# Pooling mixer, gated FFN, sparse attention and top-2 mixture-of-experts trunk

A Trainium2 kernel in Tile, and a series of changes to it. Each change is traced through the code, then its result is given.

The kernel carries 256 tokens of width 1024 through a pooling mixer, a gated FFN, grouped attention with a compressed branch, and eight experts. Outside the expert products, most large matmuls split each fp32 operand into a high F32R part and a low remainder, and `mm3` sums three products in PSUM. `Units` streams the weights: `fetch` starts a sync-queue DMA and the high copy on scalar, `low` subtracts to form the low part, and `take` hands the pair to the matmuls in the order in which they were added, or by name for a named unit. Attention runs as eight calls of `step(k)`, which overlap the scores of one half-group with the weights of the previous one, while `apply` and `finish` fill and evacuate one PSUM bank per group. Tile pools with a fixed number of slots per tag, together with the recorded reads and writes of each tile, order the engines.

## The inputs

The reference program's inputs, by name, type and shape:

~~~text
x: float32 [1, 256, 1024]
ln_g: float32 [2, 2, 1024]
ln_b: float32 [2, 2, 1024]
pool_w: float32 [1, 4, 256, 256]
pool_scale: float32 [1, 1024]
nsa_w_in: float32 [1, 1024, 2608]
nsa_pe_k: float32 [1, 32, 64]
nsa_w1_k: float32 [1, 2048, 128]
nsa_w2_k: float32 [1, 128, 64]
nsa_pe_v: float32 [1, 32, 64]
nsa_w1_v: float32 [1, 2048, 128]
nsa_w2_v: float32 [1, 128, 64]
nsa_w_out: float32 [1, 1024, 1024]
ffn_w_gu: float32 [1, 1024, 5632]
ffn_w_down: float32 [1, 2816, 1024]
moe_router: float32 [1, 1024, 8]
moe_w_gu: float32 [1, 8, 1024, 7168]
moe_w_down: float32 [1, 8, 3584, 1024]
~~~

## The kernel

This version passes the check below. Parts that the changes do not touch are left out, as marked.

~~~python
import math
from contextlib import ExitStack
import numpy as np
import concourse.bass as bass
import concourse.tile as tile
from concourse import mybir
from concourse._compat import with_exitstack
F32 = mybir.dt.float32
F32R = mybir.dt.float32r
BF16 = mybir.dt.bfloat16
I32 = mybir.dt.int32
U32 = mybir.dt.uint32
AF = mybir.ActivationFunctionType
ALU = mybir.AluOpType
AX = mybir.AxisListType
P = 128
T = 256
D = 1024
KC = 8
NPOOL = 4
WINDOWS = (2, 4, 8, 16)
FF = 2816
NFC = FF // P
NH = 16
NG = 4
HD = 64
NE = 8
FE = 3584
SMALL = 64
EXT = 32
CAP = SMALL + EXT
NEG = -1.0e30
ALPHA = 4.0 ** 0.25
EPS = 1e-5
SCALE = 0.125
BIG = 1000.0
RS = 64 / 9
_COLS = {}
# ... lines 39 to 47 left out
_NCOL = _layout()
def constants():
# ... lines 50 to 73 left out
    put("ccos", np.tile(np.cos(cang), (4, 1)))
    put("csin", np.tile(np.sin(cang), (4, 1)))
# ... lines 76 to 89 left out
    A = np.zeros((P, 4, T), np.float32)
    B = np.zeros((P, 4, P), np.float32)
# ... lines 92 to 102 left out
class Units:
    def __init__(self, nc, hl):
        self.nc, self.hl = nc, hl
        self.specs, self.high, self.ready, self.kept, self.at = [], [], [], {}, 0
        self.once, self.raw, self.base = [], [], 0
    def add(self, src, n=2048, own=None, name=None, whole=False):
        self.specs.append((src, n, own, name, whole))
    def fetch(self, k=1):
        for _ in range(k):
            if self.at == len(self.specs):
                return
            src, n, own, name, whole = self.specs[self.at]
            i = self.at
            self.at += 1
            k = i - self.base
            if k < len(self.once):
                pool, tag = self.once[k]
            else:
                pool, tag = self.raw[(k - len(self.once)) % len(self.raw)]
            raw = pool.tile([P, 2048], F32, tag=tag, name=f"raw{i}")
            self.nc.sync.dma_start(raw[:, :n], src() if callable(src) else src)
            if whole:
                self.high.append((raw, None, raw, n, name))
                continue
            if own is None:
                H = self.hl.tile([P, 2048], F32R, tag="wh", name=f"wh{i}")
                L = self.hl.tile([P, 2048], F32R, tag="wl", name=f"wl{i}")
            else:
                H, L = own()
            self.nc.scalar.activation(H[:, :n], raw[:, :n], AF.Copy)
            self.high.append((H, L, raw, n, name))
    def low(self, k=1, pool=False):
        for _ in range(k):
            if not self.high:
                return
            H, L, raw, n, name = self.high.pop(0)
            if L is not None:
                eng = self.nc.gpsimd if pool else self.nc.vector
                eng.tensor_sub(L[:, :n], raw[:, :n], H[:, :n].bitcast(F32))
            if name is None:
                self.ready.append((H, L))
            else:
                self.kept[name] = (H, L)
    def ahead(self, k=1, pool=False):
        for _ in range(k):
            self.fetch()
            self.low(pool=pool)
            while self.at < len(self.specs) and self.specs[self.at][3] is not None:
                self.fetch()
                self.low()
    def take(self, name=None):
        return self.ready.pop(0) if name is None else self.kept.pop(name)
@with_exitstack
def hybrid_trunk(ctx: ExitStack, tc: tile.TileContext, a, out):
    nc = tc.nc
    PSUM = bass.MemoryType.PSUM
    ctx.enter_context(tc.manual_schedule())
    cp = ctx.enter_context(tc.tile_pool(name="cp", bufs=1))
    actp = ctx.enter_context(tc.tile_pool(name="actp", bufs=1))
    lnp = ctx.enter_context(tc.tile_pool(name="lnp", bufs=1))
    small = ctx.enter_context(tc.tile_pool(name="small", bufs=2))
    rp = ctx.enter_context(tc.tile_pool(name="rp", bufs=1))
    rawp = ctx.enter_context(tc.tile_pool(name="rawp", bufs=4))
    front = ctx.enter_context(ExitStack())
    nsa = ctx.enter_context(ExitStack())
    W = Units(nc, front.enter_context(tc.tile_pool(name="hlp", bufs=3)))
    W.raw = [(rawp, "raw")]
    nkeep = _COLS["upper"][0]
    keep = cp.tile([P, nkeep], F32, name="keep")
    ncst = _COLS["pool0"][0] - nkeep
    cst = front.enter_context(tc.tile_pool(name="cstp", bufs=1)).tile([P, ncst], F32, name="cst")
# ... lines 174 to 177 left out
    TS = [slice(t * P, (t + 1) * P) for t in range(2)]
    NS = [slice(n * 512, (n + 1) * 512) for n in range(2)]
    def row(src, i=0):
        return bass.AP(tensor=src.tensor, offset=src.offset + i * D, ap=[[0, P], [1, D]])
    def ln_load(i, eng):
        t = lnp.tile([P, 2, D], F32, tag="ln", name=f"ln{i}")
        eng.dma_start(t[:, 0, :], row(a["ln_g"], i))
        eng.dma_start(t[:, 1, :], row(a["ln_b"], i))
        return t[:, 0, :], t[:, 1, :]
    def mm3(outp, sH, sL, mH, mL, start, stop):
        nc.tensor.matmul(outp, sH, mH, start=start, stop=False)
        nc.tensor.matmul(outp, sL, mH, start=False, stop=False)
        nc.tensor.matmul(outp, sH, mL, start=False, stop=stop)
    class Norm:
        def __init__(self, r, x, fs, gb, dst, i):
            self.r, self.x, self.fs, self.gb, self.dst, self.i = r, x, fs, gb, dst, i
            self.stats = small.tile([P, 2, 6], F32, tag="stats", name=f"stats{i}")
            self.mv = small.tile([P, 2], F32, tag="mv", name=f"mv{i}")
            self.rstd = None
        def half(self, h):
            r, s = self.r, NS[h]
            if self.fs is not None:
# ... lines 200 to 205 left out
        def steps(self):
            i, mv = self.i, self.mv
            v = small.tile([P, 1], F32, tag="v", name=f"v{i}")
            y = [small.tile([P, 1], F32, tag=f"y{k}", name=f"y{k}_{i}") for k in range(3)]
            w = [small.tile([P, 1], F32, tag=f"w{k}", name=f"w{k}_{i}") for k in range(4)]
# ... lines 211 to 229 left out
        def final(self, h):
            s = NS[h]
            nc.vector.scalar_tensor_tensor(self.dst[:, s], self.r[:, s], self.rstd, self.gb[1][:, s], op0=ALU.mult,
                                           op1=ALU.add)
    def layer_norm(r, x, fs, gb, dst, i, after=None):
        n = Norm(r, x, fs, gb, dst, i)
        for h in range(2):
            n.half(h)
        n.scale({3: lambda: n.centre(0), 6: lambda: n.centre(1)})
        for h in range(2):
            n.final(h)
            if after is not None:
                after(h)
    def transposed(src, t, q, H, L, bank, later=False):
        for j in range(4):
            c = 4 * q + j
            nc.tensor.transpose(bank[:, j * P:(j + 1) * P], src[:, c * P:(c + 1) * P], ident)
        v = bank.rearrange("p (c n) -> p c n", n=P)
        hd = H[:, 4 * q:4 * q + 4, TS[t]]
        nc.scalar.activation(hd, v, AF.Copy)
        def low():
            nc.vector.tensor_sub(L[:, 4 * q:4 * q + 4, TS[t]], v, hd.bitcast(F32))
        if later:
            return low
        low()
    ND = NFC // 2
    LAST = 4
    def own(pool, *tags):
        return lambda: [pool().tile([P, 2048], F32R, tag=t, name=f"own{t}{W.at}", bufs=1) for t in tags]
# ... lines 259 to 303 left out
    with tc.tile_pool(name="psf", bufs=2, space=PSUM) as psf:
        def fbank(tag, name):
            return psf.tile([P, 512], F32, tag=tag, name=name, bufs={"tr": 2, "gu": 2, "acc": 4}[tag])
        x0 = actp.tile([P, 2, D], F32, tag="x", name="x0")
        x1 = actp.tile([P, 2, D], F32, tag="x1", name="x1")
        xH = actp.tile([P, KC, T], F32R, tag="xTH", name="xH0")
        xL = actp.tile([P, KC, T], F32R, tag="xTL", name="xL0")
        with tc.tile_pool(name="poolp", bufs=1) as pp:
            at = _COLS["pool0"][0]
            pc = pp.tile([P, 3, 4, P], F32, name="pc")
            pw = pp.tile([P, 4, 2, 256], F32, name="pw")
            scl = pp.tile([P, D], F32, name="scl")
            pT = pp.tile([P, KC, T], F32, name="pT")
            nc.sync.dma_start(x0[:, 0, :], a["x"][:, 0, :])
            nc.gpsimd.dma_start(scl, row(a["pool_scale"]))
            nc.sync.dma_start(pc[:, 0].rearrange("p g n -> p (g n)"), a["consts"][:, at:at + 512])
            for h in range(2):
                nc.sync.dma_start(pw[:, 2 * h:2 * h + 2].rearrange("p g c d -> p (g c d)"),
                                  a["pool_w"][:, h * 1024:(h + 1) * 1024])
            nc.sync.dma_start(x0[:, 1, :], a["x"][:, 1, :])
            nc.sync.dma_start(pc[:, 1:].rearrange("p k g n -> p (k g n)"), a["consts"][:, at + 512:])
            gb = ln_load(0, nc.sync)
            nc.sync.dma_start(keep, a["consts"][:, :nkeep])
            zero = pp.tile([P, 512], BF16, name="zero")
            nc.vector.memset(zero, 0.0)
            idle = fbank("gu", "idle")
            for _ in range(9):
                nc.tensor.matmul(idle, zero[:, :P], zero, start=True, stop=True)
            py = [[fbank("acc", f"py{t}{n}") for n in range(2)] for t in range(2)]
            def pooled(t, q):
                pq = fbank("gu" if t else "tr", f"pool{t}{q}")
                for j in range(4):
                    c = 4 * q + j
                    ch = slice(c * P, (c + 1) * P)
                    o = pq[:, j * P:(j + 1) * P]
                    nc.tensor.matmul(o, x0[:, 0, ch], pc[:, t, c // 2, :], start=True, stop=t == 0)
                    if t:
                        nc.tensor.matmul(o, x0[:, 1, ch], pc[:, 2, c // 2, :], start=False, stop=True)
                nc.scalar.copy(pT[:, 4 * q:4 * q + 4, TS[t]], pq.rearrange("p (c n) -> p c n", n=P))
            def mixed(t):
                for n in range(2):
                    for g in range(2):
                        for c in range(2):
                            nc.tensor.matmul(py[t][n][:, g * 256:(g + 1) * 256], pT[:, 4 * n + 2 * g + c, TS[t]],
                                             pw[:, 2 * n + g, c, :], start=c == 0, stop=c == 1)
# ... lines 349 to 356 left out
            mixed(1)
            W.fetch(1)
            lows = []
            for t in range(2):
                def flips(q, t=t):
                    lows.append(transposed(x1[:, t, :], t, q, xH, xL, fbank("gu" if t else "tr", f"pt0{t}{q}"), True))
                layer_norm(x1[:, t, :], x0[:, t, :], py[t], gb, x1[:, t, :], f"0{t}", flips)
                W.fetch(1)
            for z in lows:
                z()
            W.low(3)
        gb = ln_load(1, nc.gpsimd)
        nc.gpsimd.dma_start(cst, a["consts"][:, nkeep:_COLS["pool0"][0]])
        kp = nsa.enter_context(tc.tile_pool(name="nsak", bufs=1))
        with tc.tile_pool(name="ffnp", bufs=2) as fp:
            acc = []
            def gate_up(j, hH, hL, k):
                WH, WL = (w.rearrange("p (c u f) -> p c u f", c=KC, u=2) for w in W.take())
                if j == 0:
                    pg = [fbank("acc", "pg0"), fbank("acc", "pu0")]
                    for sz, mz in ((WH, xH), (WH, xL), (WL, xH)):
                        for u in range(2):
                            for c in range(KC):
                                nc.tensor.matmul(pg[u][:, :T], sz[:, c, u, :], mz[:, c, :], start=sz is WH and mz is xH
                                                 and c == 0, stop=sz is WL and c == KC - 1)
                    pg = [z[:, :T] for z in pg]
                else:
                    z = fbank("gu", f"pg{j}")
                    pg = [z[:, :T], z[:, T:]]
                    for u in range(2):
                        for c in range(KC):
                            mm3(pg[u], WH[:, c, u, :], WL[:, c, u, :], xH[:, c, :], xL[:, c, :], c == 0, c == KC - 1)
                s = fp.tile([P, T], F32, tag="sil", name=f"sil{j}")
# ... lines 390 to 394 left out
            def down(i, t, h, w):
                WH, WL = (z.rearrange("p (k n) -> p k n", k=2) for z in w)
# ... lines 397 to 401 left out
            for i in range(ND):
                hs[i] = [fp.tile([P, 2, T], F32R, tag=f"h{z}", name=f"h{z}{i}", bufs=LAST + 1) for z in "HL"]
# ... lines 404 to 412 left out
            x2 = actp.tile([P, 2, D], F32, tag="x", name="x2")
# ... lines 414 to 419 left out
            xH = actp.tile([P, KC, T], F32R, tag="xTH", name="xH1")
            xL = actp.tile([P, KC, T], F32R, tag="xTL", name="xL1")
# ... lines 422 to 431 left out
        identB = cp.tile([P, P], BF16, name="identB")
        causB = cp.tile([P, P], BF16, name="causB")
        identR = cp.tile([P, P], F32R, name="identR")
        onesB = cp.tile([P, P], BF16, name="onesB")
        upB = cp.tile([P, P], BF16, name="upB")
        nc.gpsimd.memset(onesB, 1.0)
        nc.scalar.activation(small.tile([P, 1], F32, tag="v", name="table"), ident[:, :1], AF.Exp)
# ... lines 439 to 442 left out
        def project(w, pu, t):
            WH, WL = (z.rearrange("p (c n) -> p c n", c=KC) for z in w)
            for c in range(KC):
                mm3(pu[:, t * 256:(t + 1) * 256], xH[:, c, TS[t]], xL[:, c, TS[t]], WH[:, c, :], WL[:, c, :],
                    c == 0, c == KC - 1)
# ... lines 448 to 456 left out
        npool = nsa.enter_context(tc.tile_pool(name="nsap", bufs=1))
        wp = nsa.enter_context(tc.tile_pool(name="nsaw", bufs=4, reuse_waits="tile"))
        cw = npool.tile([P, 2, 80], F32, name="cw")
        nc.gpsimd.dma_start(cw, a["nsa_cmp"])
        w1 = []
        for s in range(2):
            w = kp.tile([P, 16, P], F32, tag=f"o{s}", name=f"w1_{s}")
# ... lines 464 to 466 left out
        rt = lnp.tile([P, 4, 512], F32, tag="ln", name="rt")
        ropes = []
        def rope(pu):
            n = len(ropes) % 2
            ropes.append(n)
            t1, t2 = rt[:, 2 * n, :], rt[:, 2 * n + 1, :]
            nc.vector.tensor_mul(t1.rearrange("p (t h d) -> p t h d", t=2, d=32),
                                 pu.rearrange("p (t h d) -> p t h d", t=2, d=32),
                                 cos[:, :, None, :].to_broadcast([P, 2, 8, 32]))
            sb = sin[:, :, None, :].to_broadcast([P, 2, 4, 32])
            v, w, o = (z.rearrange("p (t h s d) -> p t h s d", t=2, s=2, d=32) for z in (pu, t2, t1))
            for s in range(2):
                nc.vector.tensor_mul(w[:, :, :, s, :], v[:, :, :, 1 - s, :], sb)
            nc.vector.tensor_sub(o[:, :, :, 0, :], o[:, :, :, 0, :], w[:, :, :, 0, :])
            nc.vector.tensor_add(o[:, :, :, 1, :], o[:, :, :, 1, :], w[:, :, :, 1, :])
            return t1.rearrange("p (a d) -> p a d", d=HD)
        def keys_high(b, q3):
            tag = "p1" if b else "hl"
            kH = wp.tile([P, 8, 2, HD], F32R, tag=tag, name=f"kH{b}", bufs=2)
            nc.scalar.activation(kH, q3[:, :, None, :].to_broadcast([P, 8, 2, HD]), AF.Copy)
            return kH
        def keys_low(b, q3, kH):
            tag = "p1" if b else "hl"
            kL = wp.tile([P, 8, 2, HD], F32R, tag=tag, name=f"kL{b}", bufs=2)
            nc.vector.tensor_sub(kL, q3[:, :, None, :].to_broadcast([P, 8, 2, HD]), kH.bitcast(F32))
            return kL
        def keys_flip(b, z, src, dst, tr):
            for t in range(2):
                pt = tr(f"kt{b}{t}{z}")
# ... lines 496 to 503 left out
        def queries_split(u, q3):
            hl = wp.tile([P, 8, 2, HD], F32R, tag="hl", name=f"hlq{u}", bufs=2)
            nc.scalar.activation(hl[:, :, 0, :], q3, AF.Copy)
            nc.vector.tensor_sub(hl[:, :, 1, :], q3, hl[:, :, 0, :].bitcast(F32))
            return hl
        def queries_flip(u, hl, tr):
            for t in range(2):
                pt = tr(f"qt{u}{t}")
                for i in range(4):
                    nc.tensor.transpose(pt[:, i * P:(i + 1) * P].bitcast(F32R),
                                        hl[:, 4 * t + i].rearrange("p s d -> p (s d)"), identR)
                dst = qT[u // 2][:, 4 * (u % 2):4 * (u % 2) + 4, TS[t]]
                nc.scalar.activation(dst, pt.rearrange("p (h n) -> p h n", h=4), AF.Copy)
        vv = npool.tile([P, 2, 2, NG, HD], F32, name="vv")
        def values_in(b, pu):
            nc.scalar.activation(vv[:, b].rearrange("p t g d -> p (t g d)"), pu, AF.Copy)
        def compress_in(s, pu):
            kd = wp.tile([P, 2, 4, 2, HD], F32, tag="hl", name=f"kd{s}", bufs=2)
            nc.scalar.activation(kd.rearrange("p t g s d -> p (t g) s d"),
                                 pu.rearrange("p (a d) -> p a d", d=HD)[:, :, None, :].to_broadcast([P, 8, 2, HD]),
                                 AF.Copy)
            return kd
        def tr(name):
            return fbank("tr", name)
        q3 = rope(pf[0])
# ... lines 529 to 533 left out
        gates = npool.tile([P, 2, NH, 3], F32, name="gates")
        WH, WL = (w[:, :384].rearrange("p (c n) -> p c n", c=KC) for w in W.take())
# ... lines 536 to 538 left out
        gT = wp.tile([48, T], F32, tag="e1", name="gT")
        kTH = kp.tile([P, 2, NG, T], F32R, tag="kTH", name="kTH")
        kTL = kp.tile([P, 2, NG, T], F32R, tag="kTL", name="kTL")
        qT = [kp.tile([P, 8, T], F32R, tag=f"qT{z}", name=f"qT{z}") for z in range(2)]
# ... lines 543 to 571 left out
    psn = nsa.enter_context(tc.tile_pool(name="psn", bufs=1, space=PSUM, reuse_waits="tile"))
    def bank(tag, name):
        return psn.tile([P, 512], F32, tag=tag, name=name, bufs={"S": 3, "T": 2, "O": 2, "A": 1}[tag])
    def tr(name):
        return bank("T", name)
    def unit(name, tag="A"):
        w = W.take()
        pu = bank(tag, name)
        for t in range(2):
            project(w, pu, t)
        return pu
    kcT = [wp.tile([P, 520], F32, tag="kc", name=f"kcT{s}", bufs=2) for s in range(2)]
    kcX = npool.tile([P, NG, 2, 16], F32R, name="kcX")
    vbd = npool.tile([P, 2, 4, P], F32, name="vbd")
    pcT = npool.tile([P, 2, T], F32, name="pcT")
    for s in range(2):
        nc.gpsimd.memset(kcT[s][:, 512:], 0.0)
    def compress_flip(s):
        for t in range(2):
            pt = bank("T", f"kct{s}{t}")
            for g in range(4):
                nc.tensor.transpose(pt[:, g * P:(g + 1) * P], kd[s][:, t, g].rearrange("p s d -> p (s d)"), ident)
            src = pt.rearrange("p (g n s) -> p g n s", g=4, s=2)
            dst = kcT[s][:, :512].rearrange("p (g n) -> p g n", g=4)[:, :, t * 64:(t + 1) * 64]
            nc.scalar.copy(dst[0:64], src[0:64, :, :, 0])
            nc.vector.tensor_copy(dst[64:128], src[64:128, :, :, 1])
    h1 = {}
    stack = npool.tile([P, 64], F32, name="stack")
    even = npool.tile([P, 64], F32, name="even")
    nc.gpsimd.tensor_add(stack, ident[:, :64], ident[:, 64:])
    nc.gpsimd.tensor_scalar(stack, stack, 0.5, None, op0=ALU.mult)
    nc.gpsimd.memset(even, 1.0 / 64)
    def hidden(s):
        ph = bank("O", f"ph{s}")
        k = kcT[s]
        for j in range(16):
            win = bass.AP(tensor=k.tensor, offset=k.offset + j, ap=[list(k.ap[0]), [8, 64]])
            r = slice(j % 2 * 64, j % 2 * 64 + 64)
            nc.tensor.matmul(ph[r, :P], win, w1[s][:, j, :], start=j < 2, stop=j > 13)
        for j in range(16):
            r = slice(j % 4 * 32, j % 4 * 32 + 32)
            nc.tensor.matmul(ph[r, P:2 * P], cw[:, s, j:j + 1].to_broadcast([P, 32]), w1[s][:, j, :],
                             start=j < 4, stop=j > 11)
        hs = wp.tile([P, 2 * P], F32, tag="e1", name=f"hs{s}")
        nc.scalar.copy(hs, ph[:, :2 * P])
        return ph, hs
    def silu_part(s, h):
        ph, hs = h
        nc.tensor.matmul(ph[:, 256:320], hs[:, :P], stack, start=True, stop=False)
        nc.tensor.matmul(ph[:, 256:320], hs[:, P:], even, start=False, stop=True)
        th = wp.tile([P, 64], F32, tag="e1", name=f"th{s}")
        nc.scalar.activation(th, ph[:, 256:320], AF.Tanh)
        return th
    def silu_rest(s, h, th):
        h1[s] = wp.tile([P, 64], F32, tag="e1", name=f"h1{s}")
        nc.vector.scalar_tensor_tensor(h1[s], th, 1.0, h[0][:, 256:320], op0=ALU.add, op1=ALU.mult)
    def silu(s, h):
        silu_rest(s, h, silu_part(s, h))
    def second(s):
        pk = bank("T" if s else "S", f"pkc{s}")
        nc.tensor.matmul(pk[:64, :64], h1[s], cw[:, s, 16:], start=True, stop=True)
        kv = wp.tile([64, HD], F32, tag="e1", name=f"kv{s}")
        nc.vector.tensor_copy(kv, pk[:64, :64])
        return kv
    def ckeys(kc):
        t1 = wp.tile([64, 2, 32], F32, tag="e1", name="ct1")
        t2 = wp.tile([64, 2, 32], F32, tag="e1", name="ct2")
# ... lines 639 to 644 left out
        kh = wp.tile([64, 2, 2, HD], F32R, tag="e1", name="kh")
# ... lines 646 to 649 left out
    def ckeys_flip(kh):
        pt = bank("T", "pkcT")
        for z in range(2):
            nc.tensor.transpose(pt[:, z * 64:(z + 1) * 64].bitcast(F32R), kh[:, z].rearrange("p s d -> p (s d)"),
                                identR[:64, :64])
        nc.vector.tensor_copy(kcX.rearrange("p g z n -> p z g n"), pt[:, :P].rearrange("p (z g n) -> p z g n", z=2, g=4))
    def cvalues_spread(vc):
        rep = C("rep", 64).rearrange("p (G r) -> p G r", G=2)
        pr = bank("T", "prep")
        for G in range(2):
            nc.tensor.matmul(pr[:, G * 64:(G + 1) * 64], rep[:, G, :], vc, start=True, stop=True)
        for G in range(2):
            nc.vector.tensor_mul(vbd[:, G].rearrange("p c (s d) -> p (c s) d", s=2),
                                 pr[:, None, G * 64:(G + 1) * 64].to_broadcast([P, 8, HD]),
                                 C("bd")[:, :, None].to_broadcast([P, 8, HD]))
    def cscores(G):
        pc = bank("T", f"pc{G}")
        for t in range(2):
            for i in range(8):
                nc.tensor.matmul(pc[:, (8 * t + i) * 32:(8 * t + i + 1) * 32], qT[G][:, i, TS[t]],
                                 kcX[:, (8 * G + i) // 4].rearrange("p z n -> p (z n)"), start=True, stop=True)
        return pc
    def cmasked(G, pc):
        sc = wp.tile([P, 2, 8, 16], F32, tag="e1", name=f"sc{G}")
        s3 = sc.rearrange("p t h n -> p (t h) n")
        mk = C("maskc").rearrange("p (t n) -> p t n", t=2)[:, :, None, :].to_broadcast([P, 2, 8, 16])
        p4 = pc.rearrange("p (t h z n) -> p t h z n", t=2, z=2, n=16)
        nc.vector.tensor_add(sc, p4[:, :, :, 0, :], mk)
        nc.vector.tensor_add(sc, p4[:, :, :, 1, :], sc)
        return sc
    def cweights(G, sc):
        s3 = sc.rearrange("p t h n -> p (t h) n")
        mx = wp.tile([P, 16], F32, tag="e0", name=f"cmx{G}", bufs=12)
        nc.vector.reduce_max(mx, s3, axis=AX.X)
        nc.vector.tensor_sub(s3, s3, mx[:, :, None].to_broadcast([P, 16, 16]))
        nc.scalar.activation(sc, sc, AF.Exp, scale=SCALE)
    def cnormal(G, sc):
        s3 = sc.rearrange("p t h n -> p (t h) n")
        sm = wp.tile([P, 2, 8], F32, tag="e0", name=f"csm{G}", bufs=12)
        nc.vector.reduce_sum(sm.rearrange("p t h -> p (t h)"), s3, axis=AX.X)
        nc.vector.reciprocal(sm, sm)
        nc.vector.tensor_mul(sm, sm, gates[:, :, 8 * G:8 * G + 8, 0])
        nc.vector.tensor_mul(sm, sm, C("anyc")[:, :, None].to_broadcast([P, 2, 8]))
        nc.vector.tensor_mul(s3, s3, sm.rearrange("p t h -> p (t h)")[:, :, None].to_broadcast([P, 16, 16]))
    def cflip(G, sc):
        pt = bank("T", f"pct{G}")
        for t in range(2):
            nc.tensor.transpose(pt[:, TS[t]], sc[:, t].rearrange("p h n -> p (h n)"), ident)
        nc.vector.tensor_copy(pcT[:, G, :], pt[:, :T])
    st = {}
    def scores(k):
        g, j = divmod(k, 2)
        z = st[k] = {n: wp.tile([P, 8], F32, tag="e0", name=f"{n}{k}", bufs=12) for n in ("mx", "nm", "sm", "f")}
        z["p0"] = wp.tile([P, 4, P], F32, tag="p0", name=f"p0{k}", bufs=2)
        z["p1"] = wp.tile([P, 4, T], F32, tag="p1", name=f"p1{k}", bufs=2)
# ... lines 705 to 714 left out
    def maxima(k, part):
        z = st[k]
        K = T if part else P
# ... lines 718 to 720 left out
    def exps(k, part):
        z = st[k]
        K = T if part else P
        for n in range(2 if part else 4):
            i = 2 * (part - 1) + n if part else n
            c = 4 + i if part else i
            nc.scalar.activation(z["p1"][:, i, :] if part else z["p0"][:, i, :], z["s", part][:, n * K:(n + 1) * K],
                                 AF.Exp, bias=z["nm"][:, c:c + 1], scale=SCALE, accum_out=z["sm"][:, c:c + 1])
# ... lines 729 to 744 left out
    wx = actp.tile([P, 4, 512], F32, tag="x1", name="wx")
    wx2 = npool.tile([P, 2, 512], F32, name="wx2")
    nw = []
    def flip(k, part, eng):
# ... lines 749 to 763 left out
        else:
            nc.scalar.copy(w, pt)
    po = {}
    def apply(g):
        po[g] = bank("O", f"po{g}")
        o = [po[g][j * 64:(j + 1) * 64, :] for j in range(2)]
        for part in range(2):
            for j in range(2):
                nc.tensor.matmul(o[j], vv[:, part, 0, g, :], st[2 * g + j]["w", part], start=part == 0, stop=False)
        for b in range(2):
            for j in range(2):
                nc.tensor.matmul(o[j].rearrange("p (c q) -> p c q", c=2)[:, :, P:], vv[:, b, 1, g, :],
                                 st[2 * g + j]["w", 2][:, b * T:(b + 1) * T].rearrange("p (c q) -> p c q", c=2),
                                 start=False, stop=False)
    oo = {}
    def finish(g):
        if g == 0:
            for z in range(2):
                oo[z] = kp.tile([P, KC, T], F32R, tag=f"o{z}", name=f"o{'HL'[z]}")
        for ch in range(2):
            c = 2 * g + ch
            nc.tensor.matmul(po[g][:, ch * T:(ch + 1) * T], vbd[:, c // 4, c % 4, :], pcT[:, c // 4, :],
                             start=False, stop=ch == 1)
        ov = po[g].rearrange("p (c q) -> p c q", c=2)
        s = slice(2 * g, 2 * g + 2)
        nc.scalar.activation(oo[0][:, s, :], ov, AF.Copy)
        nc.vector.tensor_sub(oo[1][:, s, :], ov, oo[0][:, s, :].bitcast(F32))
    wt = []
    def wout(u, t, n):
        WH, WL = (z.rearrange("p (k n) -> p k n", k=2) for z in wt[u])
        for k in range(2):
            c = 2 * u + k
            mm3(acc[t, n], oo[0][:, c, TS[t]], oo[1][:, c, TS[t]], WH[:, k, NS[n]], WL[:, k, NS[n]],
                c == 0, c == KC - 1)
    def step(k, fetch=True, first=None, then=None, between=None, ends=()):
        more = k + 1 < 8
        if more:
            scores(k + 1)
        weigh(k)
        if first is not None:
            first()
        if k and k % 2 == 0:
            apply(k // 2 - 1)
        for g in ends:
            finish(g)
        flip(k, 0, nc.vector)
        flip(k, 1, nc.scalar)
        if more:
            maxima(k + 1, 0)
        flip(k, 2, nc.scalar)
        if then is not None:
            then()
        if fetch:
            W.fetch(1)
        if more:
            exps(k + 1, 0)
            for part in (1, 2):
                maxima(k + 1, part)
                exps(k + 1, part)
        return between() if between is not None else None
    wgb = rp.tile([P, KC, 2, NE], F32, name="wgb")
    lsum = rp.tile([P, 2, NE], F32, name="lsum")
    gbc = wp.tile([P, 2, KC], F32, tag="e1", name="gbc")
    ones = rp.tile([P, 1], F32, name="ones")
    wr = wp.tile([P, KC, NE], F32, tag="e1", name="wr")
# ... lines 829 to 833 left out
    wgs = npool.tile([P, 4, 2, NE], F32, name="wgs")
# ... lines 835 to 849 left out
    W.low(1)
    W.fetch(1)
    hl = queries_split(1, rope(pu))
    compress_flip(0)
    pu = unit("pvc", "O")
    kd[1] = compress_in(1, pu)
    step(0, False, between=lambda: [compress_flip(1), W.low(1)])
    queries_flip(1, hl, tr)
    ph = hidden(0)
    def first_step():
        W.low(1)
        return unit("pq2")
    pu = step(1, first=lambda: silu(0, ph), between=first_step)
    kh = ckeys(second(0))
    def second_step():
        ckeys_flip(kh)
        hl = queries_split(2, rope(pu))
        W.low(1)
        return hl
    hl = step(2, between=second_step)
    ph = hidden(1)
    sc = cmasked(0, cscores(0))
    half = silu_part(1, ph)
    queries_flip(2, hl, tr)
    def third_step():
        w = W.take()
        pu = bank("A", "pq3")
        project(w, pu, 0)
        kv = second(1)
        project(w, pu, 1)
        cnormal(0, sc)
        cflip(0, sc)
        cvalues_spread(kv)
        W.low(1)
        return pu
    pu = step(3, first=lambda: silu_rest(1, ph, half), then=lambda: cweights(0, sc), between=third_step)
    def fourth_step():
        hl = queries_split(3, rope(pu))
        W.low(1)
        W.fetch(1)
        return hl
    hl = step(4, between=fourth_step, ends=(0, 1))
    gb = ln_load(2, nc.gpsimd)
    wt.append(W.take())
    acc[0, 0] = bank("A", "out00")
    wout(0, 0, 0)
    router_sums()
    queries_flip(3, hl, tr)
    wt.append(W.take())
    def fifth_step():
        wout(1, 0, 0)
        sc = cmasked(1, cscores(1))
        W.low(1)
        return sc
    sc = step(5, False, between=fifth_step)
    step(6, False, then=lambda: cweights(1, sc))
    wt.append(W.take())
    wt.append(W.take("wo3"))
    acc[0, 1] = bank("S", "out01")
    for u in range(2):
        wout(u, 0, 1)
    def last_step():
        for n in range(2):
            acc[1, n] = bank("S", f"out1{n}")
        for u in range(2):
            wout(u, 1, 0)
        finish(2)
    step(7, False, lambda: cnormal(1, sc), lambda: cflip(1, sc), last_step)
    apply(3)
    finish(3)
    for u in range(2):
        wout(u, 1, 1)
# ... lines 922 to 924 left out
    comb = rp.tile([P, 2, NE], F32, name="comb")
    slot = rp.tile([P, 2, NE], F32, name="slot")
    flag = rp.tile([P, 1], I32, name="flag")
    most = rp.tile([P, 1], F32, name="most")
    cnt = rp.tile([P, NE], F32, name="cnt")
    rank = rp.tile([P, NE], F32, name="rank")
    perm = rp.tile([P, NE, NE], F32, name="perm")
    part = rp.tile([P, 2, NE, NE], F32, name="part")
    slotP = rp.tile([P, 2, NE], F32, name="slotP")
    combP = rp.tile([P, 2, NE], F32, name="combP")
    orderI = rp.tile([P, NE], I32, name="orderI")
    m8 = rp.tile([P, 2, 8], F32, name="m8")
    i8 = rp.tile([P, 2, 8], U32, name="i8")
    fi = rp.tile([P, 2, 2], F32, name="fi")
    lo = rp.tile([P, 2, NE], F32, name="lo")
    oh = rp.tile([P, 2, 2, NE], F32, name="oh")
    sel = rp.tile([P, 2, NE], BF16, name="sel")
    w2 = rp.tile([P, 2, 2], F32, name="w2")
    x3 = actp.tile([P, 2, D], F32, tag="x1", name="x3")
    xT = kp.tile([P, KC, T], F32, tag="kTL", name="x3T")
# ... lines 945 to 967 left out
    xsH = actp.tile([P, 2, D], F32R, tag="xTH", name="xsH")
    xsL = actp.tile([P, 2, D], F32R, tag="xTL", name="xsL")
# ... lines 970 to 1002 left out
    for z, m in zip(route(1), mids):
        z()
        if m is not None:
            m()
    pr = bank("S", "prank")
    nc.tensor.matmul(pr[:, 0:8], upB, sel[:, 0, :], start=True, stop=True)
    nc.tensor.matmul(pr[:, 8:16], onesB, sel[:, 0, :], start=True, stop=False)
    nc.tensor.matmul(pr[:, 8:16], upB, sel[:, 1, :], start=False, stop=True)
    nc.tensor.matmul(pr[:, 16:24], onesB, sel[:, 0, :], start=True, stop=False)
    nc.tensor.matmul(pr[:, 16:24], onesB, sel[:, 1, :], start=False, stop=True)
    nc.vector.scalar_tensor_tensor(slot.rearrange("p t e -> p (t e)"), sel.rearrange("p t e -> p (t e)"), -BIG,
                                   pr[:, 0:16], op0=ALU.mult, op1=ALU.add)
    nc.vector.tensor_copy(cnt, pr[:, 16:24])
    W.low(1, pool=True)
    nsa.close()
    front.close()
    ps = ctx.enter_context(tc.tile_pool(name="ps", bufs=2, space=PSUM, reuse_waits="tile"))
    def psum(tag, name):
        return ps.tile([P, 512], F32, tag=tag, name=name, bufs={"A": 4, "B": 2, "C": 2}[tag])
    experts = ctx.enter_context(ExitStack())
    def pool(name, n=1):
        return experts.enter_context(tc.tile_pool(name=name, bufs=n, reuse_waits="tile"))
    mh = [pool(f"mrawh{k}") for k in range(6)]
    dp, m1, m1x, m1b, m1c, mp, m2 = [pool(name, n) for name, n in (
        ("moed", 1), ("mraw1", 1), ("mraw1x", 1), ("mraw1b", 2), ("mraw1c", 2), ("moep", 1), ("mraw2", 3))]
    def r(pool, n=1, tag="raw"):
        return [(pool, tag)] * n
    W.once = r(m1) + r(m1b, 2) + r(m2, 3) + [(mh[k], "raw") for k in (2, 5, 1, 4, 0, 3)] + r(m1c, 2) + r(m1x) + [(actp, "x")] + \
# ... lines 1031 to 1033 left out
    def onehot(p):
        dd = dp.tile([P, ncst], F32R, tag="moed", name=f"dd{p}")[:, :640].rearrange("p (t s) -> p t s", t=2)
# ... lines 1036 to 1043 left out
        return dd
    def gather(p, dd, xe, cs, tag="C"):
        pt = psum(tag, f"ga{p}{cs[0]}")
        lo, hi = (96, 192) if p == 0 else (96, 256) if p + 1 < NE else (192, 256)
# ... lines 1048 to 1059 left out
    def slots(p):
        return [mp.tile([P, KC, n], F32, tag=f"xe{n}", name=f"xe{n}_{p}") for n in (CAP, SMALL)]
    def back(p, dd):
        dt_ = mp.tile([P, 3, 2, P], F32R, tag="dt", name=f"dt{p}", bufs=2)
# ... lines 1064 to 1117 left out
    def table():
        nc.scalar.activation(small.tile([P, 1], F32, tag="v", name="table2"), ident[:, :1], AF.Silu)
# ... lines 1120 to 1123 left out
    fill = [table, weights, order, placed, scaled]
    def step():
        W.ahead()
        if fill:
            fill.pop(0)()
    def runs(p, i, each, n, main, rest):
        ws = [W.take()[0] for _ in range(len(each) // n)]
        for part_ in (main,) if p % 2 else (rest, main) if i % 2 else (main, rest):
            for k, (c, at) in enumerate(each):
                part_(ws[k // n], c, at)
    def gate_up_e(p, G, xe):
        nb, nu = (2, 8) if G < 3 else (1, 4)
        pa = [psum("A", f"m{p}{G}{b}") for b in range(nb)]
        px = None if p % 2 else psum("A", f"m{p}{G}x")
        def main(w, c, at):
            xs = xe[1][:, c, :] if p % 2 else xe[0][:, c, EXT:]
            for b in range(nb):
                for g in range(2):
                    i = (nb + b if g == 0 else b) * 512 + at
                    nc.tensor.matmul(pa[b][g * SMALL:(g + 1) * SMALL, :], xs, w[:, i:i + 512],
                                     start=c == 0, stop=c == KC - 1)
        def rest(w, c, at):
            n = 256 * nb
            for k in range(4):
# ... lines 1148 to 1150 left out
        k = 1 if p % 2 else 2
        for u in range(0, nu, k):
            runs(p, u // k, [(c, at) for v in range(u, u + k) for c, at in
                             [(v * (8 // nu) + i, i * 1024) for i in range(8 // nu)]], 8 // nu, main, rest)
            for v in range(u, u + k):
                if v < nu - 1:
                    step()
        h = mp.tile([P, 1024], F32, tag="h", name=f"h{p}{G}")
        for b in range(nb):
            s = h[:SMALL, b * 512:(b + 1) * 512]
            nc.scalar.activation(s, pa[b][SMALL:, :], AF.Silu)
            nc.vector.tensor_mul(s, s, pa[b][:SMALL, :])
        if px is not None:
# ... lines 1164 to 1168 left out
    def flip_e(p, G, h):
        nj = 8 if G < 3 else 4
        hT = mp.tile([P, 8, CAP], F32, tag="hT", name=f"hT{p}{G}", bufs=2)
# ... lines 1172 to 1183 left out
    def down_e(p, G, hT, pd):
        last = p == NE - 1 and G == 3
        def main(w, j, at):
            for n in range(2):
                nc.tensor.matmul(pd[0][n * SMALL:(n + 1) * SMALL, :], hT[:, j, EXT:], w[:, at + n * 512:at + (n + 1) * 512],
                                 start=G == 0 and j == 0, stop=G == 3 and j == 3)
        def rest(w, j, at):
            for n in range(2):
                k = 2 * (1 - n) + j % 2
                nc.tensor.matmul(pd[1][k * EXT:(k + 1) * EXT, :], hT[:, j, :EXT], w[:, at + n * 512:at + (n + 1) * 512],
                                 start=G == 0 and j < 2, stop=G == 3 and j > 1)
        if last:
            groups = [[(0, 0), (1, 1024)], [(2, 0)], [(3, 0)]]
        else:
            k = 2 if p % 2 else 4
            groups = [[(j, j % 2 * 1024) for j in range(i, i + k)] for i in range(0, 8 if G < 3 else 4, k)]
        for i, each in enumerate(groups):
            n = min(2, len(each))
            runs(p, i, each, n, main, rest)
            for _ in range(len(each) // n):
                step()
    def combine(p, pd, dt_):
        y = actp.tile([P, 2, 2, 512], F32R, tag="x", name=f"y{p}")
        if p % 2:
            froms = [(slice(0, P), 0, pd[0])]
        else:
            lower, upper = slice(0, SMALL), slice(SMALL, P)
# ... lines 1211 to 1214 left out
        def piece(t, ns):
            pts = [psum("C", f"cb{p}{t}{n}") for n in ns]
            for z in range(2):
                for n, pt in zip(ns, pts):
                    if p % 2:
                        r = slice(n * SMALL, (n + 1) * SMALL)
                        nc.tensor.matmul(pt, dt_[r, 2, t, :], y[r, z, 0, :], start=z == 0, stop=z == 1)
                    else:
                        nc.tensor.matmul(pt, dt_[:, n, t, :], y[:, z, n, :], start=z == 0, stop=z == 1)
            for n, pt in zip(ns, pts):
                nc.vector.scalar_tensor_tensor(yacc[:, t, NS[n]], pt, (combP if p else comb)[:, t, p:p + 1],
                                               yacc[:, t, NS[n]], op0=ALU.mult, op1=ALU.add)
        return [lambda t=t, ns=ns: piece(t, ns) for t in range(2) for ns in (((0, 1),) if p % 2 else ((0,), (1,)))]
    late = None
    for p in range(NE):
        for G in range(4):
            turn = p % 2 == 0 and p + 1 < NE
            h = gate_up_e(p, G, xe)
            if turn and G == 2:
# ... lines 1234 to 1255 left out
            if G == 0:
                pd = [psum("B", f"pd{p}{n}") for n in range(1 if p % 2 else 2)]
            def late(p=p, G=G, hT=hT, pd=pd, dt_=dt_):
                down_e(p, G, hT["z"], pd)
                return combine(p, pd, dt_) if G == 3 and p + 1 < NE else []
# ... lines 1261 to 1265 left out
    y = actp.tile([P, 2, D], F32, tag="x", name="ylast")
# ... lines 1267 to 1282 left out
    with tc.If(most_reg > 0):
        with tc.tile_pool(name="ovp", bufs=1) as op_, tc.tile_pool(name="oraw", bufs=4) as oraw:
            combO = op_.tile([P, 2, NE], F32, name="combO")
# ... lines 1286 to 1288 left out
            for e, first in [(e, f) for e in range(NE) for f in ((SMALL,) if e % 2 else (CAP, CAP + P))]:
                dd = op_.tile([P, 2, P], F32R, tag="dd", name=f"odd{e}{first}")
                dt_ = op_.tile([P, 2, P], F32, tag="dt", name=f"odt{e}{first}")
                xe = op_.tile([P, KC, P], F32, tag="xe", name=f"oxe{e}{first}")
# ... lines 1293 to 1308 left out
                for G in range(4):
                    nb, nu = (2, 8) if G < 3 else (1, 4)
                    pa = [psum("A", f"om{e}{first}{G}{b}") for b in range(2 * nb)]
                    for u in range(nu):
                        w = oraw.tile([P, 2048], F32, tag="raw", name=f"ow{e}{first}{G}{u}")
# ... lines 1314 to 1319 left out
                    h = op_.tile([P, 1024], F32, tag="h", name=f"oh{e}{first}{G}")
                    hT = op_.tile([P, 8, P], F32, tag="hT", name=f"ohT{e}{G}")
# ... lines 1322 to 1330 left out
                    for u in range(2 * nb):
                        w = oraw.tile([P, 2048], F32, tag="raw", name=f"owd{e}{first}{G}{u}")
# ... lines 1333 to 1338 left out
                y = op_.tile([P, D], F32, tag="y", name=f"oy{e}{first}")
# ... lines 1340 to 1354 left out
    minus = small.tile([P, 1], F32, tag="v", name="minus")
# ... lines 1356 to 1370 left out
    def put(name, v):
        d[name] = np.ascontiguousarray(v)
# ... lines 1373 to 1394 left out
def kernel(**inputs):
# ... lines 1396 to 1399 left out
    for name, v in layout(inputs).items():
        arrays[f"in_{name}_dram"] = v
        aps[name] = nc.dram_tensor(f"in_{name}_dram", v.shape, mybir.dt.from_np(v.dtype), kind="ExternalInput").ap()
    out = nc.dram_tensor("out_0_dram", (T, D), F32, kind="ExternalOutput").ap()
# ... lines 1404 to 1408 left out
~~~

## The check

Each version is built for the chip and then run in the instruction-level simulator with its race detector on. The run must end, and the outputs must be finite and agree with the reference within bounds. A version can fail by a data race (a PSUM bank conflict among them), a semaphore race, a deadlock, NaN or inf, wrong values, a read of memory that it has not written, or a refusal by the build. The simulator fills memory that was never written with NaN and refuses most reads of bytes that still belong to an earlier tile. Tile gives a tile its slot at its first write; tiles of one tag take their slots in the order in which the code first writes them, while other ready work may be reordered; a deadlock over slots is found when the kernel is built.

## Change 1, to the kernel above

~~~diff
--- before.py
+++ after.py
@@ -320,15 +320,11 @@
             for h in range(2):
                 nc.sync.dma_start(pw[:, 2 * h:2 * h + 2].rearrange("p g c d -> p (g c d)"),
                                   a["pool_w"][:, h * 1024:(h + 1) * 1024])
+            nc.sync.dma_start(pc[:, 1:].rearrange("p k g n -> p (k g n)"), a["consts"][:, at + 512:])
             nc.sync.dma_start(x0[:, 1, :], a["x"][:, 1, :])
-            nc.sync.dma_start(pc[:, 1:].rearrange("p k g n -> p (k g n)"), a["consts"][:, at + 512:])
-            gb = ln_load(0, nc.sync)
-            nc.sync.dma_start(keep, a["consts"][:, :nkeep])
-            zero = pp.tile([P, 512], BF16, name="zero")
-            nc.vector.memset(zero, 0.0)
-            idle = fbank("gu", "idle")
-            for _ in range(9):
-                nc.tensor.matmul(idle, zero[:, :P], zero, start=True, stop=True)
+            gb = ln_load(0, nc.gpsimd)
+            nc.gpsimd.dma_start(keep, a["consts"][:, :nkeep])
+            nc.gpsimd.dma_start(cst, a["consts"][:, nkeep:at])
             py = [[fbank("acc", f"py{t}{n}") for n in range(2)] for t in range(2)]
             def pooled(t, q):
                 pq = fbank("gu" if t else "tr", f"pool{t}{q}")
@@ -356,29 +352,31 @@
             pooled(1, 1)
             mixed(1)
             W.fetch(1)
+            W.low(1, pool=True)
             lows = []
             for t in range(2):
                 def flips(q, t=t):
                     lows.append(transposed(x1[:, t, :], t, q, xH, xL, fbank("gu" if t else "tr", f"pt0{t}{q}"), True))
                 layer_norm(x1[:, t, :], x0[:, t, :], py[t], gb, x1[:, t, :], f"0{t}", flips)
                 W.fetch(1)
+                if t == 0:
+                    W.low(1, pool=True)
             for z in lows:
                 z()
-            W.low(3)
+            W.low(1)
         gb = ln_load(1, nc.gpsimd)
-        nc.gpsimd.dma_start(cst, a["consts"][:, nkeep:_COLS["pool0"][0]])
         kp = nsa.enter_context(tc.tile_pool(name="nsak", bufs=1))
         with tc.tile_pool(name="ffnp", bufs=2) as fp:
             acc = []
             def gate_up(j, hH, hL, k):
                 WH, WL = (w.rearrange("p (c u f) -> p c u f", c=KC, u=2) for w in W.take())
                 if j == 0:
-                    pg = [fbank("acc", "pg0"), fbank("acc", "pu0")]
-                    for sz, mz in ((WH, xH), (WH, xL), (WL, xH)):
+                    pg = [fbank("gu", "pg0"), fbank("acc", "pu0")]
+                    for sz, mz in ((WH, xH), (WL, xH), (WH, xL)):
                         for u in range(2):
                             for c in range(KC):
                                 nc.tensor.matmul(pg[u][:, :T], sz[:, c, u, :], mz[:, c, :], start=sz is WH and mz is xH
-                                                 and c == 0, stop=sz is WL and c == KC - 1)
+                                                 and c == 0, stop=mz is xL and c == KC - 1)
                     pg = [z[:, :T] for z in pg]
                 else:
                     z = fbank("gu", f"pg{j}")
~~~

The change moves the first norm and keep loads to the gpsimd queue, issues the cst load earlier on that queue, drops the idle matmuls, runs two W.low calls on gpsimd, puts pg0 in a gu bank and reorders its three products. Two things are to be checked: whether pg0 gets its gu bank only after the deferred lows read it, and whether each W.low finds its fetched unit before gate_up takes it.

`fbank` gives tag `"gu"` two banks. Before `gate_up` they hold `pt010` and `pt011`, the `t == 1` transposes. Each has two readers: the `AF.Copy` into `hd` and the `tensor_sub` returned as `low`. `for z in lows:` records all four subtractions before `gate_up` is defined, so `pg0` gets a bank only after both readers of a transpose, and neither reader needs `pg0`. `pu0` has an `"acc"` bank, so the two interleaved groups share none. Each group is 24 matmuls: `start` holds only at `(WH, xH)` with `c == 0`, `stop` only at `(WH, xL)` with `c == 7`, now the last.

`fetch` appends one entry to `high` and `low` pops the first. The sequence is fetch, low, fetch, low, fetch, low, so every pop finds an entry, and `ready` receives the same three units in the same order as from `W.low(3)`. Tags `wh` and `wl` have three slots each. The gpsimd subtractions touch only SBUF and stand before `ln_load(1, nc.gpsimd)` on their queue. The `WL` matmuls wait for them as recorded writes.

Verdict: it passes the check.

Result: the version passed the check.

## Change 2, on top of change 1

~~~diff
--- before.py
+++ after.py
@@ -315,8 +315,8 @@
             scl = pp.tile([P, D], F32, name="scl")
             pT = pp.tile([P, KC, T], F32, name="pT")
             nc.sync.dma_start(x0[:, 0, :], a["x"][:, 0, :])
+            nc.sync.dma_start(pc[:, 0].rearrange("p g n -> p (g n)"), a["consts"][:, at:at + 512])
             nc.gpsimd.dma_start(scl, row(a["pool_scale"]))
-            nc.sync.dma_start(pc[:, 0].rearrange("p g n -> p (g n)"), a["consts"][:, at:at + 512])
             for h in range(2):
                 nc.sync.dma_start(pw[:, 2 * h:2 * h + 2].rearrange("p g c d -> p (g c d)"),
                                   a["pool_w"][:, h * 1024:(h + 1) * 1024])
@@ -911,7 +911,6 @@
             acc[1, n] = bank("S", f"out1{n}")
         for u in range(2):
             wout(u, 1, 0)
-        finish(2)
     step(7, False, lambda: cnormal(1, sc), lambda: cflip(1, sc), last_step)
     apply(3)
     finish(3)
~~~

The change issues the pc[:, 0] load before the scl load and removes the finish(2) call from last_step. Two things are to be checked: whether chunks 4 and 5 of oo[0] and oo[1] are written before wout reads them, and whether po[2] receives its pcT product and is read out before its bank is reused.

`finish(g)` writes chunks `2 * g` and `2 * g + 1` of `oo[0]` and `oo[1]`. `ends=(0, 1)` in `step(4, ...)` fills chunks 0 to 3, and `finish(3)` fills 6 and 7; the removed call was the one with `g` equal to 2. `wout` reads chunk `c = 2 * u + k`. `wt` receives four units, and each accumulator opened at `c == 0` stops only at `c == KC - 1`, which is 7, so the sum passes through chunks 4 and 5.

`oo[0]` is named `oH`, has tag `o0` in `kp` with one slot, and follows `w1_0` there. Both are 8192 bytes per partition. `finish(0)` gave `oH` the slot, but bytes 4096 to 6143 were last written as `w1_0`. The first matmul of `mm3` reads them through `oo[0][:, c, TS[t]]`, and that read is refused. A chip would use compression weights as attention output.

`po[2]` is also faulty: `apply(2)` ends with `stop=False`, and the removed call held its `pcT` product, its stop and both reads. That loses group 2 without tripping a read, so the read of `oH` is what ends the run.

Verdict: it reads memory that it has not written, or goes out of bounds.

Result: the version read memory that it had not written, or went out of bounds.

~~~text
RuntimeError: Attempt to read data for sbuf tensor oH_3321 (id: 334) accessed memory that's potentially conflicting with
  - w1_0_2272 (line 461, id: 229)
~~~

## Change 3, on top of change 1

~~~diff
--- before.py
+++ after.py
@@ -315,8 +315,8 @@
             scl = pp.tile([P, D], F32, name="scl")
             pT = pp.tile([P, KC, T], F32, name="pT")
             nc.sync.dma_start(x0[:, 0, :], a["x"][:, 0, :])
+            nc.sync.dma_start(pc[:, 0].rearrange("p g n -> p (g n)"), a["consts"][:, at:at + 512])
             nc.gpsimd.dma_start(scl, row(a["pool_scale"]))
-            nc.sync.dma_start(pc[:, 0].rearrange("p g n -> p (g n)"), a["consts"][:, at:at + 512])
             for h in range(2):
                 nc.sync.dma_start(pw[:, 2 * h:2 * h + 2].rearrange("p g c d -> p (g c d)"),
                                   a["pool_w"][:, h * 1024:(h + 1) * 1024])
@@ -352,19 +352,17 @@
             pooled(1, 1)
             mixed(1)
             W.fetch(1)
-            W.low(1, pool=True)
             lows = []
             for t in range(2):
                 def flips(q, t=t):
                     lows.append(transposed(x1[:, t, :], t, q, xH, xL, fbank("gu" if t else "tr", f"pt0{t}{q}"), True))
                 layer_norm(x1[:, t, :], x0[:, t, :], py[t], gb, x1[:, t, :], f"0{t}", flips)
                 W.fetch(1)
-                if t == 0:
-                    W.low(1, pool=True)
             for z in lows:
                 z()
-            W.low(1)
+            W.low(3)
         gb = ln_load(1, nc.gpsimd)
+        nc.gpsimd.dma_start(cst, a["consts"][:, nkeep:_COLS["pool0"][0]])
         kp = nsa.enter_context(tc.tile_pool(name="nsak", bufs=1))
         with tc.tile_pool(name="ffnp", bufs=2) as fp:
             acc = []
~~~

The change issues the pc[:, 0] load before the scl load, replaces the spread W.low calls by one W.low(3) on vector, and adds a cst load after ln_load(1), beside the earlier one. Two things are to be checked: whether the second cst write is ordered against the first and against every cst read, and whether three fetched units await W.low(3) before gate_up takes one.

Both `cst` loads are issued on gpsimd. The first takes `a["consts"][:, nkeep:at]`, the second `a["consts"][:, nkeep:_COLS["pool0"][0]]`, and `at` is that same column, so they carry the same bytes. The Trainium skill's page "DMA: Bandwidth & Descriptors" states that a shared queue does not order two writes, but both name one tile, so the second is recorded as overwriting the first and waits for its completion. The kernel above loads `cst` only at the later line and passes, so its reads stand after that line and wait for the second write. `cstp` keeps the tile until `front.close()`.

`W.fetch(1)` runs after `mixed(1)` and after each of the two `layer_norm` calls, which leaves three entries in `high`. `W.low(3)` pops three, subtracts on vector and appends three pairs to `ready` before `gate_up` is defined. `rawp` has four slots and `hlp` three per tag, so none runs out. The subtractions need only `raw` and `H`, so they wait for no later matmul. The swapped `pc` and `scl` loads fill separate tiles.

Verdict: it passes the check.

Result: the version passed the check.
